# A change to a kernel

A Trainium2 kernel in raw Bass. Each change is traced through the code before it is run; then its result is given, and at the end why.

## The inputs

From the reference program:

~~~python
D_MODEL = 1024
BATCH = 1
SEQ = 512
DEPTH = 1
HEAD_DIM = 64
NSA_HEADS = 8
NSA_GROUPS = 2
NSA_REP = NSA_HEADS // NSA_GROUPS
CMP_BLOCK = 32
CMP_STRIDE = 16
CMP_HIDDEN = 256
SEL_BLOCK = 64
SEL_TOPK = 16
NSA_WINDOW = 512
NSA_QBLOCK = 128
SWA_HEADS = 8
SWA_KV_HEADS = 2
SWA_REP = SWA_HEADS // SWA_KV_HEADS
SWA_WINDOW = 128
SWA_QBLOCK = 128
D_FF = 4 * D_MODEL
NUM_BUCKETS = 32
MAX_DISTANCE = 1024
N_BIAS_HEADS = NSA_HEADS + SWA_HEADS
RMS_EPS = 1e-6
NSA_Q_DIM = NSA_HEADS * HEAD_DIM
NSA_KV_DIM = NSA_GROUPS * HEAD_DIM
SWA_Q_DIM = SWA_HEADS * HEAD_DIM
SWA_KV_DIM = SWA_KV_HEADS * HEAD_DIM
IN_SIZES = (NSA_Q_DIM,) + (NSA_KV_DIM,) * 6 + (3 * NSA_HEADS, SWA_Q_DIM, SWA_KV_DIM, SWA_KV_DIM, D_MODEL, D_MODEL)
IN_DIM = int(sum(IN_SIZES))
IN_OFFSETS = tuple(int(o) for o in np.cumsum(IN_SIZES)[:-1])
DEPTH_2 = 2
GRID_W = 64
CTX_LEN = 256
A_HEADS = D_MODEL // (2 * HEAD_DIM)
A_WIDTH = A_HEADS * 2 * HEAD_DIM
A_IN_WIDTH = 4 * A_WIDTH
B_KV_HEADS = 4
def setup_inputs(seed=0):
    out = dict(first_inputs(seed))
    for name, value in second_inputs(seed + 1).items():
        if name != "x":
            out[name + "_2"] = value
    return out
def setup_inputs(seed=0):
    import zlib
    import numpy as np
    out = dict(_drawn_inputs(seed))
    spreads = {}
    factors = {'attn_sinks': 8.0,
     'b_mod_2': 7.546,
     'norm_g_2': 7.92,
     'a_lambda_q1_2': 8.0,
     'a_lambda_k1_2': 200.0,
     'a_lambda_q2_2': 3.334,
     'a_lambda_k2_2': 2.982,
     'a_subln_g_2': 8.0,
     'b_sink_2': 8.0,
     'final_g_2': 20.784}
    for name, (base, spread) in spreads.items():
        noise = np.random.default_rng([zlib.crc32(name.encode()), seed]).standard_normal(out[name].shape)
        drawn = base * np.exp(spread * noise) if base else spread * noise
        out[name] = jnp.asarray(drawn.astype(out[name].dtype))
    for name, factor in factors.items():
        out[name] = (out[name] * factor).astype(out[name].dtype)
    return out
~~~

## The kernel

This version passes the check below. Parts that the changes do not touch are left out, as marked.

~~~python
from contextlib import ExitStack
import concourse.bass as bass
from concourse import mybir
F32 = mybir.dt.float32
F32R = mybir.dt.float32r
ALU = mybir.AluOpType
ACT = mybir.ActivationFunctionType
AX = mybir.AxisListType
P = 128
D = 1024
KT = D // P
S = 512
C = 256
SC = S + C
QT = S // P
HD = 64
REP = 4
NCMP = 31
HID = 256
EPS = 1e-6
SUB_EPS = 1e-5
LAM_INIT = 0.8 - 0.6
BIG = 1e30
GELU_C = 0.7978845608028654
RAW = 4
MRAW = 4
SPL = 2
SPL_ATT = 4
N_SHARED = 2
BUCKETS = 32
TBL = 640
N_ATT = 25
N_G = 16
N_UP = 8
N_OUT = 8
N_MLP = 64
N_MOD = 48
N_A = 32
N_B = 20
U_ATT = 0
U_G = U_ATT + N_ATT
U_UP = U_G + N_G
U_OUT = U_UP + N_UP
U_MLP = U_OUT + N_OUT
U_A = U_MLP + N_MLP
U_AO = U_A + N_A
U_B = U_AO + N_OUT
U_BO = U_B + N_B
U_END = U_BO + N_OUT
ATT_ORDER = [0, 1, 10, 11, 12, 2, 13, 3, 14, 4, 15, 5, 16, 6, 17, 7, 18, 8, 23, 9, 24, 19, 20, 21, 22]
U_TURN = 22
U_CPRE = [ATT_ORDER.index(5) + 1, ATT_ORDER.index(9) + 1]
IS_CMP = [2 <= s < 10 for s in ATT_ORDER]
PLAIN = [sum(not c for c in IS_CMP[:u]) for u in range(N_ATT + 1)]
G_MIX_PRE, G_MIX_POST, G_MLP_PRE, G_MLP_POST, G_A, G_B, G_FINAL = range(7)
SHUFFLE = [(i + 16) % 32 for i in range(32)]
def build(nc, t, out):
    base = 16512
    KB = 1024
    with ExitStack() as ctx:
        def at(name, kb, shape, dt=F32):
            return nc.alloc_sbuf_tensor_at(name, shape, dt, offset=base + int(kb * KB))
        def sem(name):
            return ctx.enter_context(nc.semaphore(name))
# ... lines 65 to 81 left out
        def sm(n):
            a = small[:, o_[0]:o_[0] + n]
            o_[0] += n
            return a
# ... lines 86 to 127 left out
        FW = 3 * 256 + 8
# ... lines 129 to 188 left out
        ps = ctx.enter_context(nc.psum_tensor("ps", [P, 8, 512], F32))
        def pair(n):
            return ps[:, 2 * n:2 * n + 2].rearrange("p b c -> p (b c)")
        dbias = nc.dram_tensor("dbias", [16, 8, TBL], F32, kind="Internal").ap()
        half = KT // 2
        gates = nc.dram_tensor("gates", [8, P, 2, S], F32, kind="Internal").ap()
# ... lines 195 to 216 left out
        PHASES = ["prep", "nsa", "up", "wout", "norm2", "mlp", "norm3", "heads", "ao", "norm4", "bqkv", "battn"]
        phase_end = sem("phase_end")
        def end_phase(eng, name):
            eng.drain().then_inc(phase_end, 1)
        def begin_after(eng, name):
            eng.wait_ge(phase_end, 3 * (PHASES.index(name) + 1))
        class Own:
            n = 0
        def done(ins):
            Own.n += 1
            ins.then_inc(v_self, 1)
        def settle(v):
            v.wait_ge(v_self, Own.n)
        def split(u):
            if u >= N_ATT:
                return w_h[:, u % SPL], w_l[:, u % SPL]
            n = u % SPL_ATT
            return (w_h[:, n], w_l[:, n]) if n < 2 else (w_h2[:, n - 2], w_l2[:, n - 2])
        def split_high(act, u, i=None, step=0):
            if u >= U_END and i is None:
                return
            v = lambda c: c if i is None else i * step + c
            assert step % RAW == 0
            act.wait_ge(raw_in[u % RAW], 16 * (u // RAW + 1) if i is None else i * (16 * step // RAW) + 16 * (u // RAW + 1))
            if u < N_ATT + 1:
                if u >= SPL_ATT:
                    act.wait_ge(unit, u - SPL_ATT + 1)
            else:
                act.wait_ge(unit, v(u - SPL + 1))
            nc.scalar.activation(split(u)[0], raw[:, u % RAW], ACT.Copy).then_inc(w_hi, 1)
        def load_unit(sp, u, src, i=None, step=0):
            if u >= RAW:
                sp.wait_ge(w_lo, u - RAW + 1 if i is None else i * step + (u - RAW + 1))
                if u - RAW < N_SHARED:
                    sp.wait_ge(w_lo2, u - RAW + 1)
            sp.dma_start(raw[:, u % RAW], src).then_inc(raw_in[u % RAW], 16)
        def products(u, parts, k0=0, k1=KT, first=True, last=True):
            for k in range(k0, k1):
                for wi, w in enumerate(split(u)):
                    for o, xh, xl in parts:
                        mm = nc.tensor.matmul(o, w[:, k], xh(k), start=(first and k == k0 and wi == 0),
                                              stop=(last and k == k1 - 1 and wi == 1))
                    if wi == 0:
                        for o, xh, xl in parts:
                            mm = nc.tensor.matmul(o, w[:, k], xl(k), start=False, stop=False)
            return mm
        def split_ready(pe, u, i=None, step=0):
            pe.wait_ge(w_lo, u + 1 if i is None else i * step + (u + 1))
            if u < N_SHARED:
                pe.wait_ge(w_lo2, u + 1)
        def unit_done(eng, u, i=None, step=0):
            eng.wait_ge(unit, u + 1 if i is None else i * step + (u + 1))
        NORM_SEMS = ["src", "sq", "add", "mm", "ln", "r", "t", "hi", "lo"]
# ... lines 270 to 272 left out
            def __init__(self, **counts):
                self.base = dict(Norm.ends)
                for n in NORM_SEMS:
                    Norm.ends[n] += counts.get(n, 1 if n in ("mm", "ln", "r") else 8)
                self.src, self.sq, self.add, self.mm, self.ln, self.r, self.t, self.hi, self.lo = \
                    [Norm.sems[n] for n in NORM_SEMS]
            def wait(self, eng, name, count):
                eng.wait_ge(Norm.sems[name], self.base[name] + count)
        def square_tile(act, nm, k, src, n):
            if k >= 2:
                nm.wait(act, "add", k - 1)
            nc.scalar.activation(sq[:, k % 2, 0:n], src, ACT.Square).then_inc(nm.sq, 1)
        def add_square(v, nm, k, n):
            nm.wait(v, "sq", k + 1)
            if k == 0:
                nc.vector.tensor_copy(sqsum[:, 0:n], sq[:, 0, 0:n]).then_inc(nm.add, 1)
            else:
                nm.wait(v, "add", k)
                nc.vector.tensor_tensor(sqsum[:, 0:n], sqsum[:, 0:n], sq[:, k % 2, 0:n], ALU.add).then_inc(nm.add, 1)
        def sum_features(pe, nm, n, bank, added=KT):
            nm.wait(pe, "add", added)
            mm = nc.tensor.matmul(ps[:, bank, 0:min(n, S)], ones[:], sqsum[:, 0:min(n, S)], start=True, stop=True)
            if n > S:
                mm = nc.tensor.matmul(ps[:, bank + 1, 0:n - S], ones[:], sqsum[:, S:n], start=True, stop=True)
            mm.then_inc(nm.mm, 1)
        def make_rstd(act, nm, n, bank):
            nm.wait(act, "mm", 1)
            src = ps[:, bank:bank + 2].rearrange("p b c -> p (b c)")[:, 0:n]
            nc.scalar.activation(rstd[:, 0:n], src, ACT.Ln, bias=eps_t[:], scale=1.0 / D).then_inc(nm.ln, 1)
            nm.wait(act, "ln", 1)
            nc.scalar.activation(rstd[:, 0:n], rstd[:, 0:n], ACT.Exp, scale=-0.5).then_inc(nm.r, 1)
# ... lines 304 to 347 left out
        def wait_head(eng, name, head, per, k):
            i, c = head
            if i is not None:
                eng.wait_ge(ha[name], i * (2 * per) + (c * per + k))
            elif c * per + k > 0:
                eng.wait_ge(ha[name], c * per + k)
        def all_heads(eng, turn):
            turn((None, 0), True)
            with eng.Fori(0, 3) as i:
                turn((i, 1), True)
                turn((i, 2), True)
            turn((None, 7), False)
        hb = {n: sem("hb_" + n) for n in ["ev", "rope", "free", "gt", "vt", "ve"]}
        class Attn:
            def __init__(self, name, steps, slots, width, sbuf, ptbuf, sbn, finish):
                self.steps, self.slots, self.width, self.sb, self.pt, self.sbn, self.finish = \
                    steps, slots, width, sbuf, ptbuf, sbn, finish
                self.s, self.m, self.e, self.p, self.t, self.te, self.o, self.oh, self.ol, self.k = \
                    [sem(f"{name}_{n}") for n in ("s", "m", "e", "p", "t", "te", "o", "oh", "ol", "k")]
                self.tb = 2
                self.between_pe = self.between_act = self.between_dve = lambda eng, x: None
                self.blk = [sum(len(x["blocks"]) for x in steps[:n]) for n in range(len(steps) + 1)]
                self.grp = [sum(x["last"] for x in steps[:n]) for n in range(len(steps) + 1)]
            def sbank(self, m):
                if self.slots == 4:
                    return ps[:, m % 4]
                return pair(m % 2)
# ... lines 375 to 390 left out
        def attn_out(pe, A, n):
# ... lines 392 to 396 left out
            def turn(b):
                x = A.blk[n] + b
                if x >= A.tb:
                    pe.wait_ge(A.te, x - A.tb + 1)
                o, w = st["blocks"][b]
                for r in (0, 2, 1, 3):
                    y = r % 2 * 2 + r // 2
                    mm = nc.tensor.transpose(ps[0:w, 4 + x % A.tb, y * P:(y + 1) * P],
                                             A.sb[n % A.sbn][:, r, o:o + w], ident[:])
                mm.then_inc(A.t, 1)
            def weigh(b):
                x = A.blk[n] + b
                pe.wait_ge(A.te, x + 1)
                o, w = st["blocks"][b]
                if b == 0 and st["first"] and g >= 2:
                    pe.wait_ge(A.ol, g - 1)
                for h in range(2):
                    mm = nc.tensor.matmul(ps[h * HD:(h + 1) * HD, 6 + g % 2, cols], st["v"](h)[b],
                                          A.pt[0:w, x % 4, h * 2 * P:(h + 1) * 2 * P], start=(st["first"] and b == 0),
                                          stop=(st["end"] and b == nb - 1), skip_group_check=True)
                if st["last"] and b == nb - 1:
                    mm.then_inc(A.o, 1)
                else:
                    mm.then_inc(A.k, 1)
            for b in range(nb):
                turn(b)
                A.between_pe(pe, A.blk[n] + b)
                if A.slots == 2 and b == 1:
                    attn_scores(pe, A, n + 2, (2, 3))
                if b:
                    weigh(b - 1)
            weigh(nb - 1)
        def attn_pe(pe, A):
            attn_scores(pe, A, 0)
            attn_scores(pe, A, 1)
            for n in range(len(A.steps)):
                attn_scores(pe, A, n + 2, range(REP) if A.slots == 4 else (0, 1))
                attn_out(pe, A, n)
        def attn_act(act, A):
            def turned(n):
                st = A.steps[n]
                for b, (o, w) in enumerate(st["blocks"]):
                    x = A.blk[n] + b
                    act.wait_ge(A.t, x + 1)
                    if x >= 4:
                        need = x - 3
                        gd = sum(1 for s in range(len(A.steps)) if A.steps[s]["last"] and A.blk[s + 1] <= need)
                        if gd:
                            act.wait_ge(A.o, gd)
                        if need - gd:
                            act.wait_ge(A.k, need - gd)
                    nc.scalar.activation(A.pt[0:w, x % 4], ps[0:w, 4 + x % A.tb], ACT.Copy).then_inc(A.te, 1)
                    A.between_act(act, x)
            def finished(n):
                if A.steps[n]["last"]:
                    A.finish["act"](act, A, n, A.grp[n])
# ... lines 453 to 477 left out
        def fixn(A, n):
            return sum(1 for s in A.steps[:n] if s["sink"] is not None or s["clamp"])
        def attn_dve(v, A):
            def finished(n):
                if A.steps[n]["last"]:
                    A.finish["dve"](v, A, n, A.grp[n])
# ... lines 484 to 531 left out
        def two(x):
            return x.rearrange("p (r h) -> p r h", h=2)
        def by_head(x):
            return x.rearrange("p (h r) -> p r h", h=2)
        def o_view(x):
            return x.rearrange("p (r q) -> p r q", r=REP)
        def fin1_act(act, A, n, g):
            act.wait_ge(A.o, g + 1)
            h, l = A.steps[n]["dst"]
            nc.scalar.activation(h, o_view(ps[:, 6 + g % 2]), ACT.Copy).then_inc(A.oh, 1)
        def fin1_dve(v, A, n, g):
            h, l = A.steps[n]["dst"]
            v.wait_ge(A.oh, g + 1)
            nc.vector.tensor_tensor(l, o_view(ps[:, 6 + g % 2]), h.bitcast(F32), ALU.subtract).then_inc(A.ol, 1)
        def fin2_act(act, A, n, g):
            act.wait_ge(A.oh, g + 1)
            h, l, gg, tmp = A.steps[n]["dst"]
            nc.scalar.activation(h, tmp, ACT.Copy).then_inc(A.k2, 1)
        def fin2_dve(v, A, n, g):
            h, l, gg, tmp = A.steps[n]["dst"]
            v.wait_ge(A.o, g + 1)
            if g:
                v.wait_ge(A.k2, g)
                v.wait_ge(A.ol, g)
            nc.vector.scalar_tensor_tensor(out=tmp, in0=o_view(ps[:, 6 + g % 2]), scalar=0.5, in1=gg,
                                           op0=ALU.mult, op1=ALU.mult).then_inc(A.oh, 1)
            v.wait_ge(A.k2, g + 1)
            nc.vector.tensor_tensor(l, tmp, h.bitcast(F32), ALU.subtract).then_inc(A.ol, 1)
        def halves(h):
            return slice(h * HD, (h + 1) * HD)
# ... lines 562 to 634 left out
        def gate_out(act, x):
            j, k = divmod(x, 4)
            if k == 3:
# ... lines 638 to 641 left out
                split_high(act, U_G + j + 2)
            if k == 1 and j:
                j -= 1
                act.wait_ge(g_norm, j + 1)
# ... lines 646 to 730 left out
            def low(u, i=None):
                g.wait_ge(w_hi, u + 1 if i is None else i * 4 + (u + 1))
                ks = slice(0, half) if u < N_SHARED else slice(0, KT)
                h, l = split(u)
                nc.gpsimd.tensor_tensor(l[:, ks], raw[:, u % RAW, ks], h[:, ks].bitcast(F32),
                                        ALU.subtract).then_inc(w_lo, 1)
# ... lines 737 to 749 left out
        CONSTS = 16 * 8
        @block.tensor
        def _(pe):
# ... lines 753 to 771 left out
            for u in range(N_ATT):
# ... lines 773 to 775 left out
                    r = PLAIN[u]
                    if r >= 3:
                        pe.wait_ge(res_free, r - 2)
                    if u == 0:
                        for k in range(KT):
                            nm1.wait(pe, "lo", k + 1)
                            mm = products(u, [(ps[:, 0], lambda k: x1h[:, k, :], lambda k: x1l[:, k, :])], k, k + 1,
                                          first=(k == 0), last=(k == KT - 1))
                    else:
                        mm = products(u, [(ps[:, r % 3], lambda k: x1h[:, k, :], lambda k: x1l[:, k, :])])
                else:
                    kv, kk, a = (src - 2) // 4, (src - 2) % 4 // 2, src % 2
                    if src == 2:
                        pe.wait_ge(brow_ok, 2)
                        pe.wait_ge(boot, 4)
                    if kk == 0 and a == 0:
                        pe.wait_ge(f_lo, kv + 1)
                    h, l = [w.rearrange("p (h k) m -> p h k m", h=2) for w in split(u)]
                    for k in range(4):
                        xh, xl = [bass.AP(f, kv * FW + kk * 8 + 4 * a + k, [[2 * FW, P], [256, 3], [8, 32]]) for f in (fh, fl)]
                        for n, (x, w) in enumerate(((xh, h), (xh, l), (xl, h))):
                            mm = nc.tensor.matmul(ps[0:96, 5 + kv, 0:HID], x, w[:, :, k], start=(kk + a + k + n == 0),
                                                  stop=(kk == 1 and a == 1 and k == 3 and n == 2))
                mm.then_inc(unit, 1)
                if u == 1:
                    pe.wait_ge(boot, 1)
                    sum_features(pe, nm1, S, 4)
                    pe.wait_ge(const_in, CONSTS)
                    nc.tensor.matmul(ps[0:16, 6, :], blhs[:], onehot[:, 0:512], start=True, stop=True)
                    nc.tensor.matmul(ps[0:16, 7, 0:128], blhs[:], onehot[:, 512:640], start=True, stop=True)
                    pe.wait_ge(boot, 3)
                    nc.tensor.matmul(ps[:, 5, 0:2], ones[0:HD, :], lamp[0:HD, :], start=True, stop=True).then_inc(cvec, 1)
                if u in U_CPRE:
                    kv = U_CPRE.index(u)
                    pe.wait_ge(late_in, 48)
                    pe.wait_ge(cmp_ev, kv + 1)
                    for mt in range(2):
                        mm = nc.tensor.transpose(ps[:, 7, (2 * kv + mt) * 96:(2 * kv + mt + 1) * 96],
                                                 cpre[:, kv, mt * P:(mt + 1) * P], ident[0:96, 0:96])
                    mm.then_inc(cmp_t, 1)
                if u == U_TURN:
                    compressed(pe)
            end_phase(pe, "prep")
            begin_after(pe, "prep")
            attn_pe(pe, A1)
            for x in range(A1.blk[-1], N_G * KT // 2):
                gate_tiles(pe, x)
            end_phase(pe, "nsa")
            begin_after(pe, "nsa")
            for m in range(N_UP):
                b = 2 * (m % 2)
                if m >= 2:
                    pe.wait_ge(up_free, m - 1)
                split_ready(pe, U_UP + m)
                products(U_UP + m, [(ps[:, b], lambda k: o1h[:, k, :], lambda k: o1l[:, k, :])], 0, 4)
                products(U_UP + m, [(ps[:, b + 1], lambda k: o1h[:, k, :], lambda k: o1l[:, k, :])], 4, 8).then_inc(unit, 1)
            end_phase(pe, "up")
            begin_after(pe, "up")
            def out_products(n, u0, yh, yl, wide):
                with pe.Fori(0, 2) as i:
                    for j in range(4):
                        split_ready(pe, u0 + j, i, 4)
                        pe.wait_ge(wo_free[n], i * 4 + (j + 1))
                        if wide:
                            parts = [(ps[:, 2 * (j % 2)], lambda k: yh[:, k, 0:S], lambda k: yl[:, k, 0:S]),
                                     (ps[:, 2 * (j % 2) + 1, 0:C], lambda k: yh[:, k, S:SC], lambda k: yl[:, k, S:SC])]
                        else:
                            parts = [(ps[:, j % 2], lambda k: yh[:, k, :], lambda k: yl[:, k, :])]
                        if n == 1 and j == 0:
                            for k in range(KT):
                                pe.wait_ge(ha["lo"], k + 1)
                                mm = products(u0, parts, k, k + 1, first=(k == 0), last=(k == KT - 1))
                            mm.then_inc(unit, 1)
                        else:
                            products(u0 + j, parts).then_inc(unit, 1)
            out_products(0, U_OUT, y1h, y1l, False)
            sum_features(pe, nm2a, S, 4, KT + 2)
            end_phase(pe, "wout")
            begin_after(pe, "wout")
            end_phase(pe, "norm2")
            with pe.Fori(0, 4) as i:
                for j in range(16):
                    u = U_MLP + j
                    split_ready(pe, u, i, 16)
                    pe.wait_ge(ml_f, i * 16 + (j + 1))
                    if j == 0:
                        for k in range(KT):
                            nm2b.wait(pe, "lo", k + 1)
                            mm = products(u, [(ps[:, 0], lambda k: x1h[:, k, :], lambda k: x1l[:, k, :])], k, k + 1,
                                          first=(k == 0), last=(k == KT - 1))
                    elif j < 8:
                        mm = products(u, [(ps[:, j % 4], lambda k: x1h[:, k, :], lambda k: x1l[:, k, :])])
                    else:
                        if j == 8:
                            pe.wait_ge(ml_lo, i * 8 + 7)
                            products(u, [(ps[:, j % 4], lambda k: m_h[:, k, :], lambda k: m_l[:, k, :])], 0, 7, last=False)
                            pe.wait_ge(ml_lo, i * 8 + 8)
                            mm = products(u, [(ps[:, j % 4], lambda k: m_h[:, k, :], lambda k: m_l[:, k, :])], 7, 8, first=False)
                        else:
                            mm = products(u, [(ps[:, j % 4], lambda k: m_h[:, k, :], lambda k: m_l[:, k, :])])
                    mm.then_inc(unit, 1)
            nm2b.wait(pe, "add", KT)
            nc.tensor.matmul(ps[:, 6], ones[:], sumh[:], start=True, stop=True).then_inc(nm2b.mm, 1)
            sum_features(pe, nm3a, S, 4)
            end_phase(pe, "mlp")
            begin_after(pe, "mlp")
            sum_features(pe, nm3b, SC, 6)
            end_phase(pe, "norm3")
            def project(head, pos, n):
                i, c = head
                for x in range(pos, pos + n):
                    j, k = divmod(x, KT)
                    u = U_A + 4 * c + j
                    if k == 0:
                        split_ready(pe, u, i, 8)
                        wait_head(pe, "gqkv"[j], head, 1, 1 if j else 0)
                    if i is None and c == 0 and j == 0:
                        nm3b.wait(pe, "lo", k + 1)
                    mm = products(u, [(ps[:, 0], lambda k: x2h[:, k, 0:S], lambda k: x2l[:, k, 0:S]),
                                      (ps[:, 1, 0:C], lambda k: x2h[:, k, S:SC], lambda k: x2l[:, k, S:SC])],
                                  k, k + 1, first=(k == 0), last=(k == KT - 1))
                    if k == KT - 1:
                        mm.then_inc(unit, 1)
            def attend(head, more):
                i, c = head
                pos = [0]
                aq, ak = a_q[c % 2], a_k[c % 2]
                def dense(n):
                    if more:
                        project((i, c + 1), pos[0], n)
                        pos[0] += n
                def scores(qt):
                    wait_head(pe, "m", head, 12, 2 * qt)
                    if qt == 0:
                        wait_head(pe, "on", head, 1, 0)
                    parts = [(0, C, S)] if qt >= QT else [(0, S, 0), (S, C, S)]
                    for o, n, key in parts:
                        for m in range(2):
                            ms = slice(m * HD, (m + 1) * HD)
                            mm = nc.tensor.matmul(pair(1 + 2 * m)[:, o:o + n], aq[ms, qt * P:(qt + 1) * P], ak[ms, key:key + n],
                                                  start=True, stop=True)
                            if key == S:
                                mm.then_inc(ha["s"], 1)
                def turns(qt):
                    wait_head(pe, "a", head, 6, qt + 1)
                    if qt == 0:
                        wait_head(pe, "ve", head, 1, 1)
                    else:
                        wait_head(pe, "te", head, 6, qt)
                    for b in range(6 if qt < QT else 2):
                        mm = nc.tensor.transpose(ps[:, 4 + b // 4, (b % 4) * P:(b % 4 + 1) * P],
                                                 a_p[qt % 3][0][:, b * P:(b + 1) * P], ident[:])
                    mm.then_inc(ha["t"], 1)
                wait_head(pe, "ro", head, 2, 2)
                scores(0)
                dense(2)
                wait_head(pe, "v", head, 1, 1)
                wait_head(pe, "ln", head, 1, 0)
                for b in range(6):
                    mm = nc.tensor.transpose(ps[:, 4 + b // 4, (b % 4) * P:(b % 4 + 1) * P], a_vT[:, b * P:(b + 1) * P], ident[:])
                mm.then_inc(ha["vt"], 1)
                scores(1)
                dense(4)
                for qt in range(4):
                    scores(qt + 2)
                    dense(2)
                    turns(qt)
                    dense(1 + qt % 2)
                turns(4)
                dense(2)
                wait_head(pe, "m", head, 12, 12)
                wait_head(pe, "te", head, 6, 4)
                for b in range(6):
                    mm = nc.tensor.matmul(ps[:, 6], a_v[:, b, :], a_pt[:, b, :], start=(b == 0), stop=(b == 5))
                dense(2)
                turns(5)
                dense(2)
                wait_head(pe, "te", head, 6, 6)
                for b in range(2):
                    mm = nc.tensor.matmul(ps[:, 7, 0:C], a_v[:, 4 + b, :], a_pt2[:, b, :], start=(b == 0), stop=(b == 1))
                mm.then_inc(ha["pv"], 1)
                dense(6)
                wait_head(pe, "sq", head, 1, 1)
                nc.tensor.matmul(ps[:, 4], ones[:], a_sq[:, 0:S], start=True, stop=True)
                nc.tensor.matmul(ps[:, 5, 0:C], ones[:], a_sq[:, S:SC], start=True, stop=True).then_inc(ha["st"], 1)
            project((None, 0), 0, 4 * KT)
            all_heads(pe, attend)
            end_phase(pe, "heads")
            begin_after(pe, "heads")
            out_products(1, U_AO, x2h, x2l, True)
            end_phase(pe, "ao")
            begin_after(pe, "ao")
            sum_features(pe, nm4, SC, 6)
            end_phase(pe, "norm4")
            for u in range(N_B):
                split_ready(pe, U_B + u)
                if u >= 2:
                    pe.wait_ge(hb["free"], u - 1)
                parts = [(ps[:, 2 * (u % 2)], lambda k: x2h[:, k, 0:S], lambda k: x2l[:, k, 0:S])]
                if 8 <= u < 12:
                    parts.append((ps[:, 2 * (u % 2) + 1, 0:C], lambda k: x2h[:, k, S:SC], lambda k: x2l[:, k, S:SC]))
                if u == 0:
                    for k in range(KT):
                        nm4.wait(pe, "lo", k + 1)
                        mm = products(U_B, parts, k, k + 1, first=(k == 0), last=(k == KT - 1))
                    mm.then_inc(unit, 1)
                else:
                    products(U_B + u, parts).then_inc(unit, 1)
                if u == 13:
                    for n in range(2):
                        if n:
                            pe.wait_ge(hb["ve"], 1)
                        for b in range(6):
                            mm = nc.tensor.transpose(ps[:, 4 + b // 4, (b % 4) * P:(b % 4 + 1) * P],
                                                     b_vT[:, n, b * P:(b + 1) * P], ident[:])
                        mm.then_inc(hb["vt"], 1)
            end_phase(pe, "bqkv")
            begin_after(pe, "bqkv")
            attn_pe(pe, A2)
            end_phase(pe, "battn")
            begin_after(pe, "battn")
            out_products(2, U_BO, x1h, x1l, False)
            sum_features(pe, nm5, S, 4)
        @block.scalar
        def _(act):
            for h in range(4):
                hs = slice(2 * h, 2 * h + 2)
                act.dma_start(xin[:, hs], t["xT"][:, hs]).then_inc(x_in[h], 16)
            act.wait_ge(gains_in, 16)
            for k in range(KT):
                if k % 2 == 0:
                    act.wait_ge(x_in[k // 2], 16)
                nc.scalar.activation(x1h[:, k, :], xin[:, k, :], ACT.Copy, scale=gains[:, G_MIX_PRE, k:k + 1]).then_inc(nm1.hi, 1)
                if k == 1:
                    split_high(act, 0)
                if k == 3:
                    split_high(act, 1)
            split_high(act, 2)
            for k in range(KT):
                square_tile(act, nm1, k, xin[:, k, :], S)
            split_high(act, 3)
            for u in range(N_ATT):
                unit_done(act, u)
                if u + SPL_ATT <= N_ATT:
                    split_high(act, u + SPL_ATT)
                if u == 0:
                    make_rstd(act, nm1, S, 4)
                    act.wait_ge(boot, 4)
                    nc.scalar.activation(lame, lame, ACT.Exp).then_inc(cvec, 1)
                if u in (0, 1):
                    act.wait_ge(raw_ev, u + 1)
                    for g in range(2):
                        for op in range(2):
                            src = vT[g * HD:(g + 1) * HD, u].rearrange("p (t o) -> p t o", o=2)[:, :, op]
                            ins = nc.scalar.activation(fh[op * HD:(op + 1) * HD, u, g * 256:(g + 1) * 256], src, ACT.Copy)
                            ins.then_inc(f_hi, 1)
                    nc.scalar.activation(fh[:, u, 512:520 + 0], pos[:, u, 0:8], ACT.Copy).then_inc(f_hi, 1)
                    nc.scalar.activation(fh[:, u, 520:528], pos[:, u, 8:16], ACT.Copy).then_inc(f_hi, 1)
                if ATT_ORDER[u] == 18:
                    act.wait_ge(gate_ev, 1)
                    nc.scalar.activation(vT[:, 3, :], vT[:, 3, :], ACT.Tanh, scale=0.5).then_inc(th_a, 1)
                if u == U_TURN - 1:
                    act.wait_ge(gel_t, 1)
                    nc.scalar.activation(gl2[:], gl1[:], ACT.Tanh, scale=GELU_C).then_inc(th_a, 1)
            split_high(act, N_ATT + 1)
            end_phase(act, "prep")
            begin_after(act, "prep")
            act.wait_ge(strips_in, 512)
            attn_act(act, A1)
            for x in range(A1.blk[-1], 4 * N_G + 2):
                gate_out(act, x)
            end_phase(act, "nsa")
            begin_after(act, "nsa")
            for m in range(N_UP):
                unit_done(act, U_UP + m)
                split_high(act, U_UP + m + 2)
                act.wait_ge(up_y, m + 1)
                nc.scalar.activation(y1h[:, m, :], ty[:, m % 2, :], ACT.Copy).then_inc(up_hi, 1)
            end_phase(act, "up")
            begin_after(act, "up")
            act.dma_start(crow[:].rearrange("p v k -> p (v k)"), bass.AP(t["crow"].tensor, 0, [[0, P], [1, 2 * D]])
                          ).then_inc(crow_in, 16)
            with act.Fori(0, 2) as i:
                for j in range(4):
                    unit_done(act, U_OUT + j, i, 4)
                    split_high(act, U_OUT + j + 2, i, 4)
                    nc.scalar.activation(f_t[:, bass.ds(i * 4 + j, 1), :].rearrange("p a s -> p (a s)"), ps[:, j % 2],
                                         ACT.Copy).then_inc(wo_f[0], 1)
                    nm2a.wait(act, "add", i * 4 + (j + 1))
                    nc.scalar.activation(sq[:, j % 2, 0:S], ps[:, j % 2], ACT.Square).then_inc(wo_free[0], 1)
            make_rstd(act, nm2a, S, 4)
            end_phase(act, "wout")
            begin_after(act, "wout")
            for c in range(MRAW - 1):
                act.dma_start(mraw[:, c], t["w_mod"][c].rearrange("p (k m) -> p k m", k=KT)).then_inc(mod_in[c], 16)
            for k in range(KT):
                nm2b.wait(act, "src", k + 1)
                nc.scalar.activation(x1h[:, k, :], hc[:, k, 0:S], ACT.Copy, scale=gains[:, G_MLP_PRE, k:k + 1]).then_inc(nm2b.hi, 1)
            for k in range(KT):
                square_tile(act, nm2b, k, hc[:, k, 0:S], S)
            act.wait_ge(crow_in, 16)
            nc.scalar.activation(ctanh[:], crow[:], ACT.Tanh, scale=0.5).then_inc(c_tanh, 1)
            end_phase(act, "norm2")
            begin_after(act, "norm2")
            act.wait_ge(mod_ev, 1)
            with act.Fori(0, 4) as i:
                for j in range(16):
                    unit_done(act, U_MLP + j, i, 16)
                    split_high(act, U_MLP + j + 2, i, 16)
                    if j < 8:
                        nc.scalar.activation(relu[:, j % 2, :], ps[:, j % 4], ACT.Relu).then_inc(ml_relu, 1)
                        act.wait_ge(ml_sq, i * 8 + (j + 1))
                        nc.scalar.activation(m_h[:, j, :], msq[:, j % 2, :], ACT.Copy).then_inc(ml_hi, 1)
                    if j % 4 != 3:
                        c = j // 4 * 3 + j % 4 + MRAW - 1
                        act.wait_ge(mod_mul, i * 24 + 2 * (c - MRAW + 1) + 2)
                        act.dma_start(mraw[:, c % MRAW], t["w_mod"][bass.ds(i * 12 + c, 1)].rearrange("o p (k m) -> p (o k) m", k=KT)
                                      ).then_inc(mod_in[c % MRAW], 16)
            for c in range(MRAW - 1):
                act.wait_ge(mod_in[c], 16 * (N_MOD // MRAW + 1))
            for k in range(KT):
                square_tile(act, nm3a, k, f_t[:, k, :], S)
            act.wait_ge(varf_ok, 1)
            nc.scalar.activation(rstd[:, 0:S], varf[:], ACT.Ln).then_inc(nm3a.ln, 1)
            nm3a.wait(act, "ln", 1)
            nc.scalar.activation(rstd[:, 0:S], rstd[:, 0:S], ACT.Exp, scale=-0.5).then_inc(nm3a.r, 1)
            end_phase(act, "mlp")
            begin_after(act, "mlp")
            for k in range(KT):
                nm3b.wait(act, "src", k + 1)
                square_tile(act, nm3b, k, hc[:, k, :], SC)
            make_rstd(act, nm3b, SC, 6)
            def shifted(nm, l):
                for k in range(KT):
                    nm.wait(act, "t", k + 1)
                    for w, a, b in ((0, 0, S), (1, S, SC)):
                        ins = nc.scalar.activation(x2h[:, k, a:b], xn2[:, k % 2, a:b], ACT.Identity,
                                                   bias=mod[:, l * 24 + k, w:w + 1])
                    ins.then_inc(nm.hi, 1)
            shifted(nm3b, 0)
            end_phase(act, "norm3")
            begin_after(act, "norm3")
            act.dma_start(cos_t[:], t["cos"]).then_inc(tab_in, 16)
            act.dma_start(sin_t[:], t["sin"]).then_inc(tab_in, 16)
            def take(head, j, ahead):
                i, c = head
                unit_done(act, U_A + 4 * c + j, i, 8)
                src = pair(0)[:, 0:SC]
                if j == 0:
                    nc.scalar.activation(a_q[c % 2][:], src, ACT.Copy, scale=-0.125).then_inc(ha["q"], 1)
                elif j == 1:
                    nc.scalar.activation(a_k[c % 2][:], src, ACT.Copy).then_inc(ha["k"], 1)
                elif j == 2:
                    nc.scalar.activation(a_vT[:], src, ACT.Copy).then_inc(ha["v"], 1)
                else:
                    nc.scalar.activation(a_g[c % 2][:], src, ACT.Tanh, scale=0.5).then_inc(ha["gt"], 1)
                if ahead:
                    split_high(act, U_A + 4 * c + j + 2, i, 8)
            def attend(head, more):
                i, c = head
                def exps(qt, m):
                    n = SC if qt < QT else C
                    cc = 2 * (qt % 3) + m
                    wait_head(act, "m", head, 12, 2 * qt + m + 1)
                    buf = a_p[qt % 3][m][:, 0:n]
                    nc.scalar.activation(buf, buf, ACT.Exp, bias=negm[:, cc:cc + 1], scale=-1.0,
                                         accum_out=sums[:, cc:cc + 1]).then_inc(ha["e"], 1)
                def turned(qt):
                    wait_head(act, "t", head, 6, qt + 1)
                    if qt < QT:
                        nc.scalar.activation(a_pt[:, :, qt * P:(qt + 1) * P],
                                             pair(2)[:, 0:SC].rearrange("p (b q) -> p b q", b=6), ACT.Copy).then_inc(ha["te"], 1)
                    else:
                        nc.scalar.activation(a_pt2[:, :, (qt - QT) * P:(qt - QT + 1) * P],
                                             pair(2)[:, 0:C].rearrange("p (b q) -> p b q", b=2), ACT.Copy).then_inc(ha["te"], 1)
                exps(0, 0)
                exps(0, 1)
                wait_head(act, "vt", head, 1, 1)
                nc.scalar.activation(a_v[:].rearrange("p b e -> p (b e)"), pair(2)[:, 0:SC], ACT.Copy).then_inc(ha["ve"], 1)
                exps(1, 0)
                exps(1, 1)
                if more:
                    take((i, c + 1), 0, True)
                for qt in range(6):
                    if qt < 4:
                        exps(qt + 2, 0)
                        if qt == 2 and more:
                            take((i, c + 1), 1, True)
                        exps(qt + 2, 1)
                    if qt == 5 and more:
                        take((i, c + 1), 2, True)
                    turned(qt)
                wait_head(act, "pv", head, 1, 1)
                wait_head(act, "o", head, 1, 0)
                nc.scalar.activation(a_sq[:], pair(3)[:, 0:SC], ACT.Square).then_inc(ha["sq"], 1)
                if more:
                    take((i, c + 1), 3, True)
                wait_head(act, "st", head, 1, 1)
                nc.scalar.activation(rstd[:], pair(2)[:, 0:SC], ACT.Ln, bias=seps_t[:], scale=1.0 / P).then_inc(ha["ln"], 1)
                wait_head(act, "ln", head, 1, 1)
                nc.scalar.activation(rstd[:], rstd[:], ACT.Exp, scale=-0.5).then_inc(ha["r"], 1)
            for j in range(4):
                take((None, 0), j, True)
            all_heads(act, attend)
            end_phase(act, "heads")
            begin_after(act, "heads")
            for k in range(KT):
                nc.scalar.activation(x2h[:, k, :], o2[:, k, :], ACT.Copy).then_inc(ha["hi"], 1)
            for j in range(N_OUT):
                unit_done(act, U_AO + j)
                split_high(act, U_AO + j + 2)
                act.wait_ge(wo_free[1], 2 + j + 1)
                square_tile(act, nm4, j, hc[:, j, :], SC)
            end_phase(act, "ao")
            begin_after(act, "ao")
            make_rstd(act, nm4, SC, 6)
            shifted(nm4, 1)
            end_phase(act, "norm4")
            begin_after(act, "norm4")
            act.dma_start(bm0[:], t["bm0"]).then_inc(tab_in, 16)
            act.dma_start(bm1[:], t["bm1"]).then_inc(tab_in, 16)
            for u in range(N_B):
                unit_done(act, U_B + u)
                split_high(act, U_B + u + 2)
                b = u % 2
                if u < 8:
                    nc.scalar.activation(b_q[:, u, :], ps[:, 2 * b], ACT.Copy, scale=-0.125).then_inc(hb["free"], 1)
                elif u < 10:
                    nc.scalar.activation(b_k[:, u - 8, :], pair(b)[:, 0:SC], ACT.Copy).then_inc(hb["free"], 1)
                elif u < 12:
                    nc.scalar.activation(b_vT[:, u - 10, :], pair(b)[:, 0:SC], ACT.Copy).then_inc(hb["free"], 1)
                else:
                    nc.scalar.activation(b_g[:, u - 12, :], ps[:, 2 * b], ACT.Tanh, scale=0.5).then_inc(hb["gt"], 1)
                    if u == 14:
                        pass
            end_phase(act, "bqkv")
            begin_after(act, "bqkv")
            attn_act(act, A2)
            end_phase(act, "battn")
            begin_after(act, "battn")
            for j in range(N_OUT):
                if j < N_OUT - 2:
                    unit_done(act, U_BO + j)
                    split_high(act, U_BO + j + 2)
                act.wait_ge(wo_free[2], 2 + j + 1)
                square_tile(act, nm5, j, hc[:, j, 0:S], S)
            make_rstd(act, nm5, S, 4)
        @block.vector
        def _(v):
            nc.vector.memset(ones[:], 1.0)
            nc.vector.memset(eps_t, EPS)
            nc.vector.memset(seps_t, SUB_EPS)
            nc.vector.memset(zero, 0.0)
            nc.vector.memset(fh[:].bitcast(F32), 0.0)
            nc.vector.memset(fl[:].bitcast(F32), 0.0)
            nc.vector.memset(kcmp[:], 0.0).then_inc(boot, 1)
            v.wait_ge(gains_in, 16)
            def low_half(u):
                v.wait_ge(w_hi, u + 1)
                h, l = split(u)
                nc.vector.tensor_tensor(l[:, half:KT], raw[:, u % RAW, half:KT], h[:, half:KT].bitcast(F32),
                                        ALU.subtract).then_inc(w_lo2, 1)
            for k in range(KT):
                if k == 2:
                    low_half(0)
                if k == 6:
                    low_half(1)
                nm1.wait(v, "hi", k + 1)
                nc.vector.scalar_tensor_tensor(out=x1l[:, k, :], in0=xin[:, k, :], scalar=gains[:, G_MIX_PRE, k:k + 1],
                                               in1=x1h[:, k, :].bitcast(F32), op0=ALU.mult, op1=ALU.subtract).then_inc(nm1.lo, 1)
            for k in range(KT):
                add_square(v, nm1, k, S)
            v.wait_ge(const_in, CONSTS)
            done(nc.vector.tensor_scalar(nsinks, sinks, -1.0, None, ALU.mult))
            done(nc.vector.tensor_scalar(subs, subg, 0.5 * (1.0 - LAM_INIT), None, ALU.mult))
            lv = lamv[0:HD].rearrange("p (a b) -> p a b", b=2)
            nc.vector.tensor_tensor(lamp[0:HD], lv[:, :, 0], lv[:, :, 1], ALU.mult).then_inc(boot, 2)
            v.wait_ge(cvec, 1)
            nc.vector.tensor_copy(brow[:, 0:512], ps[0:16, 6, :]).then_inc(brow_ok, 1)
            nc.vector.tensor_copy(brow[:, 512:640], ps[0:16, 7, 0:128]).then_inc(brow_ok, 1)
            nc.vector.tensor_copy(lame, ps[:, 5, 0:2]).then_inc(boot, 1)
            def normed(nm, k, src, gain, dst_t, n):
                if k >= 2:
                    nm.wait(v, "lo", k - 1)
                nc.vector.scalar_tensor_tensor(out=dst_t(k), in0=src, scalar=gain, in1=rstd[:, 0:n],
                                               op0=ALU.mult, op1=ALU.mult).then_inc(nm.t, 1)
            def lowed(nm, k, dst_t, lo_dst, hi_src):
                nm.wait(v, "hi", k + 1)
                nc.vector.tensor_tensor(lo_dst(k), dst_t(k), hi_src(k).bitcast(F32), ALU.subtract).then_inc(nm.lo, 1)
            def norm_tiles(nm, src, gain, dst_t, lo_dst, hi_src, n):
                nm.wait(v, "r", 1)
                for k in range(KT):
                    normed(nm, k, src(k), gain(k), dst_t, n)
                    if k:
                        lowed(nm, k - 1, dst_t, lo_dst, hi_src)
                lowed(nm, KT - 1, dst_t, lo_dst, hi_src)
            nm1.wait(v, "r", 1)
            rs1 = rstd[:, 0:S]
            for u in range(N_ATT):
                src_u = ATT_ORDER[u]
                if IS_CMP[u]:
                    if src_u in (5, 9):
                        unit_done(v, u)
                        kv = (src_u - 2) // 4
                        nc.vector.tensor_copy(cpre[:, kv, :], ps[0:96, 5 + kv, 0:HID]).then_inc(cmp_ev, 1)
                    continue
                b = PLAIN[u] % 3
                unit_done(v, u)
                if u in (0, 1):
                    nc.vector.tensor_tensor(vT[:, u, :], ps[:, b], rs1, ALU.mult).then_inc(raw_ev, 1)
                    v.wait_ge(raw_ev, u + 1)
                    nc.vector.memset(tick[:, 0:1], 0.0).then_inc(res_free, 1)
                    for g in range(2):
                        for op in range(2):
                            v.wait_ge(f_hi, 6 * u + 4)
                            src = vT[g * HD:(g + 1) * HD, u].rearrange("p (t o) -> p t o", o=2)[:, :, op]
                            dsl = (slice(op * HD, (op + 1) * HD), u, slice(g * 256, (g + 1) * 256))
                            done(nc.vector.tensor_tensor(fl[dsl], src, fh[dsl].bitcast(F32), ALU.subtract))
                    v.wait_ge(f_hi, 6 * u + 6)
                    for a, b in ((0, 8), (8, 16)):
                        done(nc.vector.tensor_tensor(fl[:, u, 512 + a:512 + b], pos[:, u, a:b],
                                                     fh[:, u, 512 + a:512 + b].bitcast(F32), ALU.subtract))
                    settle(v)
                    nc.vector.memset(tick[:, 1:2], 0.0).then_inc(f_lo, 1)
                elif src_u < 14:
                    nc.vector.scalar_tensor_tensor(out=q_n[:, src_u - 10, :], in0=ps[:, b], scalar=-0.125, in1=rs1,
                                                   op0=ALU.mult, op1=ALU.mult).then_inc(res_free, 1)
                elif src_u < 16:
                    nc.vector.tensor_tensor(k_all[:, src_u - 14, :], ps[:, b], rs1, ALU.mult).then_inc(res_free, 1)
                elif src_u < 18:
                    nc.vector.tensor_tensor(vT[:, src_u - 16, :], ps[:, b], rs1, ALU.mult).then_inc(res_free, 1)
                elif src_u == 18:
                    nc.vector.tensor_tensor(vT[:, 3, :], ps[:, b], rs1, ALU.mult).then_inc(gate_ev, 1)
                    v.wait_ge(gate_ev, 1)
                    nc.vector.memset(tick[:, 0:1], 0.0).then_inc(res_free, 1)
                elif src_u < 23:
                    nc.vector.scalar_tensor_tensor(out=q_s[:, src_u - 19, :], in0=ps[:, b], scalar=-0.125, in1=rs1,
                                                   op0=ALU.mult, op1=ALU.mult).then_inc(res_free, 1)
                elif src_u == 23:
                    nc.vector.tensor_tensor(k_all[:, 2, :], ps[:, b], rs1, ALU.mult).then_inc(res_free, 1)
                else:
                    nc.vector.tensor_tensor(vT[:, 2, :], ps[:, b], rs1, ALU.mult).then_inc(res_free, 1)
                if u in U_CPRE:
                    kv = U_CPRE.index(u)
                    v.wait_ge(cmp_t, kv + 1)
# ... lines 1321 to 1389 left out
            def post_norm(nmb, gain_row, n2):
                for k in range(KT):
                    done(nc.vector.scalar_tensor_tensor(out=f_t[:, k, :], in0=f_t[:, k, :], scalar=gains[:, gain_row, k:k + 1],
                                                        in1=rstd[:, 0:S], op0=ALU.mult, op1=ALU.mult))
                for k in range(KT):
                    settle(v)
                    nc.vector.tensor_tensor(hc[:, k, 0:S], hc[:, k, 0:S], f_t[:, k, :], ALU.add).then_inc(nmb.src, 1)
                    if k:
                        add_square(v, nmb, k - 1, n2)
                add_square(v, nmb, KT - 1, n2)
# ... lines 1400 to 1486 left out
                def low(k):
                    nm.wait(v, "hi", k + 1)
                    for a, b, mul, shift in parts(k):
                        ins = nc.vector.scalar_tensor_tensor(out=x2l[:, k, a:b], in0=xn2[:, k % 2, a:b], scalar=shift,
                                                             in1=x2h[:, k, a:b].bitcast(F32), op0=ALU.add, op1=ALU.subtract)
                    ins.then_inc(nm.lo, 1)
# ... lines 1493 to 1507 left out
            def rotate(head, n, ready):
                x = (a_q, a_k)[n][head[1] % 2]
                wait_head(v, ready, head, 1, 1)
                wait_head(v, "ro", head, 2, n)
                nc.vector.tensor_tensor(ropea[:, 2, :], x[:, 0:S], cos_t[:], ALU.mult).then_inc(ha["c"], 1)
                nc.vector.stream_shuffle(ropea[:, 0, :], x[:, 0:S], SHUFFLE).then_inc(ha["c"], 1)
                wait_head(v, "c", head, 6, 3 * n + 2)
                nc.vector.tensor_tensor(ropea[:, 1, :], ropea[:, 0, :], sin_t[:], ALU.mult).then_inc(ha["c"], 1)
                wait_head(v, "c", head, 6, 3 * n + 3)
                nc.vector.tensor_tensor(x[:, 0:S], ropea[:, 1, :], ropea[:, 2, :], ALU.add).then_inc(ha["ro"], 1)
            def gate_up(head):
                g = a_g[head[1] % 2]
                wait_head(v, "gt", head, 1, 1)
                nc.vector.scalar_tensor_tensor(out=g[:], in0=g[:], scalar=1.0, in1=pair(0)[:, 0:SC], op0=ALU.add,
                                               op1=ALU.mult).then_inc(ha["g"], 1)
            def gated(head):
                g = a_g[head[1] % 2]
                wait_head(v, "sq", head, 1, 1)
                wait_head(v, "g", head, 1, 1)
                nc.vector.tensor_tensor(g[:], g[:], pair(3)[:, 0:SC], ALU.mult).then_inc(ha["on"], 1)
            def output(head):
                i, c = head
                wait_head(v, "r", head, 1, 1)
                wait_head(v, "on", head, 1, 1)
                dst = o2[:, c, :] if i is None else o2[:, bass.ds(i * 2 + c, 1), :].rearrange("p a s -> p (a s)")
                nc.vector.scalar_tensor_tensor(out=dst, in0=a_g[c % 2][:], scalar=subs, in1=rstd[:], op0=ALU.mult,
                                               op1=ALU.mult).then_inc(ha["o"], 1)
            def attend(head, more):
                i, c = head
                def mins(qt):
# ... lines 1538 to 1561 left out
                for qt in range(6):
                    combine(qt)
                    if qt == 0 and c > 0:
                        output((i, c - 1))
                    if qt < 4:
                        mins(qt + 2)
                    if qt in (3, 4) and more:
                        rotate((i, c + 1), qt - 3, "qk"[qt - 3])
                gated(head)
                if more:
                    gate_up((i, c + 1))
            rotate((None, 0), 0, "q")
# ... lines 1574 to 1632 left out
def _units(w):
    import numpy as np
    k, m = w.shape
    return np.ascontiguousarray(w.reshape(k // 1024, 8, 128, m // 128, 128).transpose(3, 0, 2, 1, 4))
# ... lines 1637 to 1667 left out
def kernel(x, norm_mix_pre, norm_mix_post, norm_mlp_pre, norm_mlp_post, w_in, cmp_pos_k, cmp_w1_k, cmp_w2_k, cmp_pos_v,
# ... lines 1669 to 1675 left out
    def cols(a):
        a = np.asarray(a)
        return np.moveaxis(a.reshape(a.shape[:-1] + (-1, P)), -1, 0)
    def tmajor(a):
        a = np.asarray(a)
        return a.reshape(a.shape[0], KT, P).transpose(2, 1, 0)
    def pair_heads(n_kv, rep, w):
        i = np.arange(n_kv * rep * HD).reshape(n_kv // 2, 2, rep, HD)
        return w + i.transpose(0, 2, 1, 3).reshape(-1)
# ... lines 1685 to 1724 left out
    for name, a in ins.items():
        a = np.ascontiguousarray(a)
        arrays["in_" + name] = a
        t[name] = nc.dram_tensor("in_" + name, a.shape, mb.dt.from_np(a.dtype), kind="ExternalInput").ap()
    out = nc.dram_tensor("out", (P, KT, S), mb.dt.float32, kind="ExternalOutput").ap()
# ... lines 1730 to 1734 left out
~~~

## The check

Each version is built for the chip and then run in the instruction-level simulator with its race detector on. The run must end, and the outputs must be finite and agree with the reference within bounds. A version can fail by a data race, a semaphore race, a deadlock, NaN or inf, wrong values, a read of memory that it has not written, or a refusal by the build. The simulator fills memory that was never written with NaN and refuses most reads of bytes that still belong to an earlier tile.

## Change 1, to the kernel above

~~~diff
--- before.py
+++ after.py
@@ -928,7 +928,7 @@
                     mm.then_inc(ha["t"], 1)
                 wait_head(pe, "ro", head, 2, 2)
                 scores(0)
-                dense(2)
+                dense(4)
                 wait_head(pe, "v", head, 1, 1)
                 wait_head(pe, "ln", head, 1, 0)
                 for b in range(6):
@@ -938,23 +938,21 @@
                 dense(4)
                 for qt in range(4):
                     scores(qt + 2)
-                    dense(2)
+                    dense(4)
                     turns(qt)
-                    dense(1 + qt % 2)
+                dense(2)
                 turns(4)
-                dense(2)
                 wait_head(pe, "m", head, 12, 12)
                 wait_head(pe, "te", head, 6, 4)
                 for b in range(6):
                     mm = nc.tensor.matmul(ps[:, 6], a_v[:, b, :], a_pt[:, b, :], start=(b == 0), stop=(b == 5))
-                dense(2)
                 turns(5)
                 dense(2)
                 wait_head(pe, "te", head, 6, 6)
                 for b in range(2):
                     mm = nc.tensor.matmul(ps[:, 7, 0:C], a_v[:, 4 + b, :], a_pt2[:, b, :], start=(b == 0), stop=(b == 1))
                 mm.then_inc(ha["pv"], 1)
-                dense(6)
+                dense(4)
                 wait_head(pe, "sq", head, 1, 1)
                 nc.tensor.matmul(ps[:, 4], ones[:], a_sq[:, 0:S], start=True, stop=True)
                 nc.tensor.matmul(ps[:, 5, 0:C], ones[:], a_sq[:, S:SC], start=True, stop=True).then_inc(ha["st"], 1)
~~~

### Trace

1. Hunks, all in the TensorE `attend` of phase "heads":
 - Hunk 1: `dense(2)` after `scores(0)` becomes `dense(4)`.
 - Hunk 2, loop body: `dense(2)` between `scores(qt + 2)` and `turns(qt)` becomes `dense(4)`, and `dense(1 + qt % 2)` after `turns(qt)` goes.
 - Hunk 2, after the loop: a `dense(2)` now stands before `turns(4)`. Those after `turns(4)` and after the `a_v` matmuls into bank 6 go. The last `dense(6)` becomes `dense(4)`.
 - Touched: banks 0 and 1, `pos`, `unit`, and the waits inside `project` on `w_lo`, `ha["g"]`, `ha["q"]`, `ha["k"]`, `ha["v"]`.

2. Total count. Before: 2+4+(3+4+3+4)+2+2+2+6 = 32. After: 4+4+16+2+2+4 = 32. Both equal `4 * KT`, so all four units of the next head finish and `unit` gets four increments. The total is sound.

3. Positions for the first call, `attend((None, 0), True)`, where the projected head is `(None, 1)`:
 - x = 0..3 after `scores(0)`, 4..7 after `scores(1)`.
 - qt=0: 8..11; qt=1: 12..15; qt=2: 16..19; qt=3: 20..23.
 - New `dense(2)` before `turns(4)`: 24, 25. After `turns(5)`: 26, 27. Last: 28..31.
 `project` waits at k == 0, so at x = 0, 8, 16, 24: `wait_head(pe, "gqkv"[j], head, 1, 1 if j else 0)`.

4. x=0, j=0: the wait is `ha["g"] >= 1`. It stays in the same call place as before. The other products of unit 0 only move earlier and carry no further wait. The weights are U_A+4, split by `take((None, 0), 2, True)`. Closed.

5. x=8, j=1: does `ha["q"] >= 2` come? ScalarE gives it in `take((i, c + 1), 0, True)`, after `exps(1, 1)`. That needs the minima of qt 1 and `vt`; `scores(1)` and the `vt` transposes are both issued before x=8. `unit_done` for j=0 is met by x=7. U_A+5 was split by the head-0 take of j=3. This point needs no later TensorE work on the printed lines.

6. x=16, j=2: `ha["k"] >= 2` comes from `take(..., 1, True)`, placed in ScalarE's qt=2 after `exps(4, 0)`. Before it stand `turned(0)` and `turned(1)`, which need `turns(0)` and `turns(1)`; both are issued by then. `exps(4, 0)` needs `ha["m"] >= 9`, from VectorE after `scores(4)`, which precedes `dense(4)` in qt=2. The buffer `a_p[1]` is free once `turns(1)` has run. The bodies of `mins` and `combine` are left out; nothing printed demands `turns(2)` here. Unit j=1 ended at x=15. This wait appears to be met.

7. x=24, j=3: can `ha["v"] >= 2` arrive? `wait_head` with i None, c=1, per=1, k=1 gives the value 2. The start-up `take((None, 0), 2, True)` raised it once, to 1. The only printed line that raises it again is `nc.scalar.activation(a_vT[:], src, ACT.Copy).then_inc(ha["v"], 1)` in `take(..., 2, ...)`.
 ScalarE reaches that take at `if qt == 5 and more:`. In its order, iteration qt=4 comes first and ends in `turned(4)`, which executes `wait_head(act, "t", head, 6, qt + 1)`, that is `ha["t"] >= 5`.

8. Who raises `ha["t"]` to 5? Each `turns` ends in `mm.then_inc(ha["t"], 1)`. `turns(0)` to `turns(3)` give 4. The fifth is `turns(4)`, now issued after the `dense(2)` that holds x=24. TensorE waits for `ha["v"]` before `turns(4)`; ScalarE waits for `ha["t"]` before `take(..., 2)`. Each is behind the other in its own instruction stream, and those streams proceed in program order. The Trainium skill's overview gives each engine its own instruction stream, joined to the others only by semaphores, so nothing else can let either pass.

9. Could another increment rescue it? The `vt` transposes use `ha["vt"]`, a different name. VectorE only consumes these results; `rotate` and `gate_up` raise `c`, `ro` and `g`. In the old order x reached 24 only after `turns(5)`, since 20 stood before `turns(4)`, 22 and 24 after; ScalarE could pass `turned(4)` and take the v unit. The old order shows the same wait being satisfiable, which confirms the count.

10. Remaining places. The PV matmuls into banks 6 and 7 keep their `m` and `te` waits, and the final statistics keep the `sq` wait. Banks 0 and 1 are still written for a new unit only after the previous take. No new race appears, and nothing changes in shape or operand, so the build has nothing new to refuse.

11. Weighing: the cycle in steps 7 and 8 holds on every schedule and is met in the first head, before any output is written. No earlier printed access is unordered by the change. The forecast is that the run stops with TensorE waiting on `ha["v"]` and ScalarE on `ha["t"]`.

Verdict before the run: it deadlocks (chance of passing: 2 in 100).

### Result

The version deadlocked.

~~~text
DeadlockException: Deadlock detected!
simulate(): machine quiescent with 32 timeline(s) still parked — deadlock:
  core 0 I-10899: parked on SemWait { wait: SyncWait { sync_type: semaphore, id: 196, ant_name: Some("ha_sq"), wait_mode: sem_ge_imm, wait_value: Some(1), wait_reg: None }, receive_overhead_ns: 11 }
  core 0 I-12141: parked on SemWait { wait: SyncWait { sync_type: semaphore, id: 105, ant_name: Some("w_lo"), wait_mode: sem_ge_reg, wait_value: None, wait_reg: Some("SP_tmp_553") }, receive_overhead_ns: 0 }
  core 0 I-3932: parked on SemWait { wait: SyncWait { sync_type: semaphore, id: 182, ant_name: Some("ha_v"), wait_mode: sem_ge_imm, wait_value: Some(2), wait_reg: None }, receive_overhead_ns: 29 }
  core 0 I-8160: parked on SemWait { wait: SyncWait { sync_type: semaphore, id: 193, ant_name: Some("ha_t"), wait_mode: sem_ge_imm, wait_value: Some(5), wait_reg: None }, receive_overhead_ns: 8 }
~~~

## Trying a fix

Steps 7 and 8 found it: the wait on ha_v for 2 is TensorE at x=24, and the wait on ha_t for 5 is ScalarE in `turned(4)`. The moved `dense(2)` must follow `turns(4)`; the parked ha_sq and w_lo waits are consequences.

~~~diff
--- before.py
+++ after.py
@@ -941,6 +941,6 @@
                     dense(4)
                     turns(qt)
+                turns(4)
                 dense(2)
-                turns(4)
                 wait_head(pe, "m", head, 12, 12)
                 wait_head(pe, "te", head, 6, 4)
~~~

`turns(4)` needs ha_a and ha_te but no v unit, so ha_t reaches 5 and ScalarE passes to `take(..., 2, True)`. Its unit ends at x=23, hence ha_v reaches 2 and x=24 may run. The count stays 4+4+16+2+2+4 = 32. The x=16 wait was passed in the failed run. The remaining risk is a second fault in later heads or in the left-out `mins` and `combine`, which seems small. Chance of passing: 93 in 100.

The patched version passed the check.

The pass confirms that with `turns(4)` ahead of x = 24 every head completes in the simulator; the patched version was not run on a chip. The patch cures the cycle and keeps the count of 32. It gives up one part of the change, the two projection tiles between `turns(3)` and `turns(4)`. The other moves passed together, so none is proven alone. No other printed place needs mending.

## Why change 1 failed

The deciding rule is that an engine may not wait for an increment which the other engine issues only after waiting for something later in the first engine's own stream. It comes from the code's own waits, with the overview's separate instruction streams joined only by semaphores. Before the change, the tile that opens unit j = 3 was issued after `turns(5)`, so ScalarE could always pass `turned(4)` and take the v unit first. A chip would hang too (not run): the Trainium skill's page on hangs lists unsatisfiable semaphore waits as a cause.

The trace in hindsight. The cause reached is the one reported. Steps 7 and 8 decided it, and both hold. Recounted: 32 tiles before and after, x = 24 first after 4+4+16, 20 tiles before the old `turns(4)` and 24 before the old `turns(5)`, `ha["m"]` at 9 for `exps(4, 0)`. Step 6 left the bodies of `mins` and `combine` open. ScalarE had passed the take of j = 1 and the first four turns when it parked, so the wait at x = 16 was met. Step 10's claim of no new race is supported in the simulator by the patched version, which differs from the failing one only in the order of `turns(4)` and the `dense(2)` beside it.

To carry over. When filler work that carries its own waits is moved between handshakes of two engines, recount at which tile each wait falls, and check that the other engine issues the awaited increment before it waits for anything this engine issues later.
